# A change to a kernel

A Trainium2 kernel in raw Bass. Each change is traced through the code before it is run; then its result is given, and at the end why.

## The inputs

From the reference program:

~~~python
D_MODEL = 1024
BATCH = 1
SEQ = 1024
DEPTH = 1
GRID_W = 64
CTX_LEN = 256
RWKV_WIDTH = 512
RWKV_HEAD = 64
RWKV_HEADS = RWKV_WIDTH // RWKV_HEAD
DECAY_LORA = 32
AAA_LORA = 32
GATE_LORA = 96
DIFF_WIDTH = D_MODEL - RWKV_WIDTH
DIFF_HEAD = 64
DIFF_HEADS = DIFF_WIDTH // (2 * DIFF_HEAD)
D_FF = 2816
CONV_W = 3
Q_BLOCK = 128
ROPE_THETA = 10000.0
NORM_EPS = 1e-6
LN_X_EPS = 64e-5
SUBLN_EPS = 1e-5
ATTN_SCALE = DIFF_HEAD ** -0.5
RWKV_SPLITS = (RWKV_WIDTH, 2 * RWKV_WIDTH, 3 * RWKV_WIDTH,
               3 * RWKV_WIDTH + DECAY_LORA, 3 * RWKV_WIDTH + DECAY_LORA + AAA_LORA)
RWKV_COLS = 3 * RWKV_WIDTH + DECAY_LORA + AAA_LORA + GATE_LORA
DIFF_QK = DIFF_HEADS * 2 * DIFF_HEAD
DIFF_V = DIFF_HEADS * 2 * DIFF_HEAD
IN_COLS = RWKV_COLS + 2 * DIFF_QK + DIFF_V
DEPTH_2 = 2
N_META = 16
N_MIXERS = 2
N_CONV_LAYERS = (DEPTH_2 + 1) // 2
N_GLA_LAYERS = DEPTH_2 // 2
DN_ALPHA = (2 * DEPTH_2) ** 0.25
DN_BETA = (8 * DEPTH_2) ** -0.25
LN_EPS = 1e-5
RMS_EPS = 1e-6
def setup_inputs(seed=0):
    out = dict(first_inputs(seed))
    for name, value in second_inputs(seed + 1).items():
        if name != "x":
            out[name + "_2"] = value
    return out
def setup_inputs(seed=0):
    import zlib
    import numpy as np
    out = dict(_drawn_inputs(seed))
    spreads = {}
    factors = {'g_pre_mix': 2.872,
     'g_post_mix': 3.077,
     'g_pre_ffn': 2.941,
     'g_post_ffn': 3.453,
     'w2_fwd': 7.788,
     'a0_fwd': 8.0,
     'w2_bwd': 8.0,
     'a0_bwd': 8.0,
     'ln_x_w': 5.985,
     'ln_x_b': 8.0,
     'lam_k1': 3.397,
     'lam_q2': 8.0,
     'subln_w': 4.074,
     'ffn_conv_b': 4.678,
     'conv_b_in_2': 8.0,
     'conv_b_dw_2': 8.0,
     'conv_norm_g_2': 8.0,
     'conv_norm_b_2': 8.0,
     'conv_b_out_2': 3.739,
     'gla_b_a_2': 8.0,
     'gla_norm_g_2': 8.0}
    for name, (base, spread) in spreads.items():
        noise = np.random.default_rng([zlib.crc32(name.encode()), seed]).standard_normal(out[name].shape)
        drawn = base * np.exp(spread * noise) if base else spread * noise
        out[name] = jnp.asarray(drawn.astype(out[name].dtype))
    for name, factor in factors.items():
        out[name] = (out[name] * factor).astype(out[name].dtype)
    return out
~~~

## The kernel

This version passes the check below. Parts that the changes do not touch are left out, as marked.

~~~python
from contextlib import ExitStack
from concourse import mybir
F32 = mybir.dt.float32
F32R = mybir.dt.float32r
I32 = mybir.dt.int32
ALU = mybir.AluOpType
ACT = mybir.ActivationFunctionType
AX = mybir.AxisListType
P = 128
BANK = 512
D = 1024
KD = D // P
SEQ, CTX, META = 1024, 256, 16
RW, HEAD = 512, 64
LORA, GATE = 32, 96
DIFF = 512
RWKV_COLS = 3 * RW + 2 * LORA + GATE
FF = 2816
KF = FF // P
NT = SEQ // P
# ... lines 21 to 23 left out
LAM_INIT = 0.8 - 0.6
L2 = META + SEQ
DN_ALPHA = 4 ** 0.25
TAPS = 31
GK, GV = 128, 256
GH = 4
LEVELS = (1, 2, 4, 8, 16, 32, 64)
SLOT = KD * 512
class Core:
# ... lines 33 to 35 left out
        self.queue = {e: [] for e in self.NAMES}
# ... lines 37 to 39 left out
        self.held = {e: [] for e in self.NAMES}
        self.dma_count = {}
        self.dma_sems = {}
    def last(self, eng):
        return (self.done[eng], self.count[eng]) if self.count[eng] else None
    def waits(self, eng, after):
        need = []
        for item in after:
# ... lines 48 to 52 left out
            sem, value = item
            if self.waited[eng].get(id(sem), 0) < value:
                self.waited[eng][id(sem)] = value
                need.append((sem, value))
        return need
    def put(self, eng, step, *after, signal=True, loose=False):
        own = [] if (loose or eng == "pe") else [self.last(eng)]
        need = self.waits(eng, [*after, *own, *self.held[eng]])
        self.held[eng] = []
# ... lines 62 to 65 left out
    def dma(self, eng, name, out, in_, *after):
        if name not in self.dma_sems:
            self.dma_sems[name] = self.ctx.enter_context(self.nc.semaphore(f"dma_{name}"))
            self.dma_count[name] = 0
        self.dma_count[name] += 16
        sem = self.dma_sems[name]
        need = self.waits(eng, [*after, *(self.held[eng] if eng != "sp" else [])])
        self.queue[eng].append((need, lambda e: e.dma_start(out, in_), (sem, 16)))
        return (sem, self.dma_count[name])
    def everything(self):
        return [self.last(e) for e in ("pe", "dve", "act", "pool")]
    def new_phase(self):
        for e in ("pe", "dve", "act", "pool"):
            self.held[e] = self.held[e] + self.everything()
    def emit(self):
        tail = [(self.dma_sems[n], v) for n, v in self.dma_count.items()]
        block = self.ctx.enter_context(self.nc.Block())
        def run(name, eng):
            for need, step, inc in self.queue[name]:
                for sem, value in need:
                    eng.wait_ge(sem, value)
# ... lines 87 to 94 left out
        def _(eng):
            run("sp", eng)
            for sem, value in tail:
                eng.wait_ge(sem, value)
class Ring:
    def __init__(self, slots):
        self.slots, self.readers, self.at = slots, [[] for _ in slots], -1
    def take(self):
        self.at = (self.at + 1) % len(self.slots)
        return self.at, self.slots[self.at], list(self.readers[self.at])
    def read(self, index, *counts):
        self.readers[index] = list(counts)
class Arena:
    def __init__(self, tensor, cols):
        self.t, self.at, self.cols = tensor, 0, cols
    def take(self, n, **shape):
        n0, self.at = self.at, self.at + n
        assert self.at <= self.cols, (self.at, self.cols)
        return self.view(n0, n, **shape)
    def view(self, at, n, **shape):
        v = self.t[:, at:at + n]
        if shape:
            names = list(shape)
            v = v.rearrange("p (" + " ".join(names) + " rest) -> p " + " ".join(names) + " rest", **shape)
        return v
class Kernel:
    def __init__(self, nc, io, ctx):
        self.nc, self.io = nc, io
# ... lines 123 to 125 left out
        self.sb = Arena(ctx.enter_context(nc.sbuf_tensor("sbuf_all", [P, cols], F32)), cols)
        self.ps = ctx.enter_context(nc.psum_tensor("psum_all", [P, 8 * BANK], F32))
        self.banks(8)
    def banks(self, n, first=0):
        self.bank = Ring([self.ps[:, (first + i) * BANK:(first + i + 1) * BANK] for i in range(n)])
        for i in range(n):
            self.bank.readers[i] = self.c.everything()
    def mm(self, out, lhsT, rhs, start, stop, *after, signal=False):
        return self.c.put("pe", lambda e: e.matmul(out, lhsT, rhs, start=start, stop=stop, skip_group_check=True),
                          *after, signal=signal)
    def turn(self, out, in_, ident, *after, signal=False):
        return self.c.put("pe", lambda e: e.transpose(out, in_, ident), *after, signal=signal)
    def act(self, out, in_, func, *after, scale=1.0, bias=0.0, accum=None, loose=False):
        kw = {} if accum is None else {"accum_out": accum}
        return self.c.put("act", lambda e: e.activation(out, in_, func, bias=bias, scale=scale, **kw), *after,
                          loose=loose)
    def copy(self, eng, out, in_, *after, loose=False):
        if eng == "act":
            return self.act(out, in_, ACT.Copy, *after, loose=loose)
        return self.c.put(eng, lambda e: e.tensor_copy(out, in_), *after, loose=loose)
    def tt(self, out, a, b, op, *after, eng="dve", loose=False):
        return self.c.put(eng, lambda e: e.tensor_tensor(out, a, b, op), *after, loose=loose)
    def ts(self, out, a, s1, s2, op0, op1, *after, eng="dve", loose=False):
        if s2 is None:
            return self.c.put(eng, lambda e: e.tensor_scalar(out, a, s1, None, op0), *after, loose=loose)
        return self.c.put(eng, lambda e: e.tensor_scalar(out, a, s1, s2, op0, op1), *after, loose=loose)
    def stt(self, out, a, s, b, op0, op1, *after, loose=False):
        return self.c.put("dve", lambda e: e.scalar_tensor_tensor(out, a, s, b, op0, op1), *after, loose=loose)
    def recip(self, out, a, *after):
        return self.c.put("dve", lambda e: e.reciprocal(out, a), *after)
# ... lines 156 to 158 left out
        c, sb = self.c, self.sb
        self.ident = sb.take(P)
        self.ones = sb.take(P)
        self.zero = sb.view(42000, P)
        self.fill(self.zero, 0.0)
        ready = self.fill(self.ones, 1.0)
        def select(out, in_, pattern, base, mult, op, fill=0.0):
# ... lines 166 to 169 left out
        self.before, self.upto = sb.take(P), sb.take(P)
# ... lines 171 to 196 left out
        ready = self.copy("pool", self.heads, same[64])
        self.consts_ready = [ready]
        cols, rows = {}, []
        def vec(name, ap, n, width=P):
            rows.append((name, ap, n, width))
        io = self.io
# ... lines 203 to 238 left out
        total = sum(r[2] for r in rows if r)
# ... lines 240 to 242 left out
        at = group = 0
        batch = []
        self.col, self.par_at = {}, {}
# ... lines 246 to 264 left out
    def open_weights(self, slots=3):
# ... lines 266 to 268 left out
        self.weights = Ring([self.sb.view(self.w_at + i * SLOT, SLOT) for i in range(slots)])
        self.w_queue = []
    def load_block(self, parts):
        i, slot, free = self.weights.take()
        got = None
        for view, src in parts(slot):
            got = self.c.dma("sp", f"w{i}", view, src, free)
        return i, slot, got
    def w_block(self, w, c0, n, k0=0, k=KD):
        def parts(slot):
            view = slot[:, 0:k * n].rearrange("p (k n) -> p k n", n=n)
            yield view, w[k0 * P:(k0 + k) * P, c0:c0 + n].rearrange("(k p) n -> p k n", p=P)
        i, slot, got = self.load_block(parts)
        return i, slot[:, 0:k * n].rearrange("p (k n) -> p k n", n=n), got
# ... lines 283 to 285 left out
        self.mod = self.sb.take(48)
# ... lines 287 to 310 left out
    def rstd(self, out, ssq, n, eps, *after):
        t = self.ts(out, ssq, 1.0 / n, eps, ALU.mult, ALU.add, *after)
        t = self.act(out, out, ACT.Sqrt, t)
        return self.recip(out, out, t)
    def turn_rows(self, rows, tiles, emit, after, kt=KD):
        for j in range(kt):
            bi, bank, free = self.bank.take()
            for n, i in enumerate(tiles):
                t = self.turn(bank[:, n * P:(n + 1) * P], rows(i)[:, j * P:(j + 1) * P], self.ident,
                              after, free, self.consts_ready, signal=(n == len(tiles) - 1))
            self.bank.read(bi, emit(j, bank[:, 0:len(tiles) * P], t))
        return t
    def first_norm(self):
        c, sb = self.c, self.sb
        self.hT_at = sb.at
        self.hT = sb.take(KD * ALL, k=KD)
# ... lines 327 to 330 left out
        junk = sb.take(D)
# ... lines 332 to 334 left out
        got = [c.dma("act", f"rows{g}", raw[:, g, 0:n, :], src[:, i0:i0 + n, :]) for g, (src, i0, n, _) in enumerate(groups)]
        s = 0
        for g, (_, _, n, _) in enumerate(groups):
# ... lines 338 to 342 left out
        for g, (_, _, n, col) in enumerate(groups):
# ... lines 344 to 347 left out
            def emit(j, bank, t, col=col, n=n, scale=scale, shift=shift):
                out = self.hT[:, j, col:col + n * P]
                if j % 2:
                    return self.act(out, bank, ACT.Identity, t, self.mod_ready, scale=scale[:, j:j + 1],
                                    bias=shift[:, j:j + 1], loose=True)
                return self.ts(out, bank, scale[:, j:j + 1], shift[:, j:j + 1], ALU.mult, ALU.add, t,
                               self.mod_ready, loose=True)
            last = self.turn_rows(lambda i, g=g: raw[:, g, i, :], range(n), emit, t)
        sb.at = mark
        self.hT_ready = [c.last("act"), c.last("dve")]
        return last
    def dense(self, w, c0, n, rhs, spans, emit, after, kt=KD):
        wi, wt, got = self.w_block(w, c0, n, k=kt)
# ... lines 361 to 365 left out
    def product(self, lhs, rhs, spans, kt, m, after, emit):
        for s, (a, b) in enumerate(spans):
            bi, bank, free = self.bank.take()
            for k in range(kt):
                t = self.mm(bank[0:m, 0:b - a], lhs(k), rhs(k, a, b), k == 0, k == kt - 1, after, free,
                            signal=(k == kt - 1))
            self.bank.read(bi, emit(s, bank[0:m, 0:b - a], t))
    def attention(self):
        c, sb, io = self.c, self.sb, self.io
        self.yd_at = sb.at
        self.ydT = sb.take(4 * SEQ, h=4)
# ... lines 377 to 379 left out
        cos, sin, turn = sb.take(SEQ), sb.take(SEQ), sb.take(P)
# ... lines 381 to 383 left out
        hT = lambda k_, a, b: self.hT[:, k_, a:b]
        ready = self.hT_ready
# ... lines 386 to 406 left out
        wi, wv, got = self.w_block(io["w_in"][0], RWKV_COLS + 2 * DIFF, DIFF)
# ... lines 408 to 415 left out
        sb.at = rope_at
# ... lines 417 to 422 left out
        bi, bank, free = self.bank.take()
# ... lines 424 to 432 left out
        ssq = sb.take(32)
        o_rows = self.ydT.rearrange("p h (i e) -> p h i e", e=P)
        self.banks(2, first=6)
# ... lines 436 to 485 left out
        junk = sb.take(P)
        for n in range(len(work) + 1):
# ... lines 488 to 491 left out
                turns(n - 1, 4)
            if n < len(work):
                score(n, 1)
            if n:
                turns(n - 1, 8)
# ... lines 497 to 502 stand in the diff
        for h in range(4):
            for i in range(NT):
                o = o_rows[:, h, i, :]
                t = self.ts(o, o, ssq[:, h * NT + i:h * NT + i + 1], None, ALU.mult, ALU.bypass, r, loose=True)
            for g in range(2):
# ... lines 508 to 510 left out
                t2 = self.ts(yT[:, h, g * 512:(g + 1) * 512], bank, self.col["subln_w"], 1.0 - LAM_INIT, ALU.mult,
# ... lines 512 to 515 left out
        sb.at = self.yd_at
# ... lines 517 to 520 left out
    def rwkv_project(self):
        c, sb, io = self.c, self.sb, self.io
# ... lines 523 to 535 left out
        hT = lambda k_, a, b: self.hT[:, k_, a:b]
        rank = {}
        def evac(raw, free, m):
            def emit(s, bank, t):
                a, b = spans[s]
                return self.copy("act", raw[0:m, where[s]:where[s] + b - a], bank, t, free, loose=True)
            return emit
        def conv(dst, raw, taps, m, after, with_ctx=True):
# ... lines 544 to 549 left out
        for part, dst in enumerate((rk[:, :, 0], rk[:, :, 1], None)):
# ... lines 551 to 569 left out
        wi, w, got = self.w_block(io["w_in"][0], 3 * RW, 2 * LORA + GATE)
        for c0, m, name, dst in ((0, 2 * LORA, "lconv", self.wa), (2 * LORA, GATE, "gconv", self.gl)):
# ... lines 572 to 584 left out
        c, sb, io = self.c, self.sb, self.io
# ... lines 586 to 588 left out
        sb.at = self.w_at
        self.yacc = yacc = sb.take(NT * RW, i=NT)
        self.kk = sb.take(ALL)
        self.lora = sb.take(2 * RW, d=2)
        g2 = sb.take(RW)
        S = [sb.take(P) for _ in range(2)]
# ... lines 595 to 610 left out
        sb.at = self.hT_at
# ... lines 612 to 615 left out
        sb.at = self.rwkv_keep
# ... lines 617 to 704 left out
        for lo, dst, bias in ((0, lw, self.col["w0_fwd" if fwd else "w0_bwd"]), (LORA, aa, self.col["a0_fwd" if fwd else "a0_bwd"])):
# ... lines 706 to 749 left out
        bi, bank, free = self.bank.take()
# ... lines 751 to 761 left out
    def invert(self, g, chunks, st, fwd, j):
# ... lines 763 to 789 left out
        at = g["agbh"][:, :, 0:P]
        bi, bank, free = self.bank.take()
# ... lines 792 to 838 left out
        bi, bank, free = self.bank.take()
# ... lines 840 to 846 left out
        bi, bank, free = self.bank.take()
# ... lines 848 to 857 left out
        t2 = self.tt(two(g["N"]), two(bank[:, 256:512]), hb, ALU.mult, loose=True)
        self.bank.read(bi, t2)
        self.tt(two(g["M"]), ib, two(g["M"]), ALU.subtract)
        for ci, n in enumerate(chunks):
            N = g["N"][:, ci * P:(ci + 1) * P]
# ... lines 863 to 872 left out
    def chunk_step(self, g, ci, n, st, S, si, first, j, fwd, final):
# ... lines 874 to 876 left out
        M, N = g["M"][:, ci * P:(ci + 1) * P], g["N"][:, ci * P:(ci + 1) * P]
        ready = [g["t"], self.state_at]
# ... lines 879 to 910 left out
    def rwkv_output(self, yacc, bonus, g2, lora_ready):
        c, sb, io = self.c, self.sb, self.io
        c.new_phase()
        sb.at = self.hT_at
        yrT_at = sb.at
        self.yrT = sb.take(4 * SEQ, j=4)
        lnw, lnb = sb.take(RW), sb.take(RW)
        stat = sb.take(128)
        sq = self.sb.t[:, self.rwkv_keep + 200:self.rwkv_keep + 200 + 4096]
        got = [c.dma("act", "lnx", t, io[n].partition_broadcast(P)[:, 0, :], c.everything()) for n, t in (("ln_x_w", lnw), ("ln_x_b", lnb))]
        y = yacc.rearrange("p i (h f) -> p (i h) f", f=HEAD)
        s3 = sq.rearrange("p (g f) -> p g f", f=HEAD)
        mean, var = stat[:, 0:64], stat[:, 64:128]
# ... lines 924 to 931 left out
        row = lambda x: x.unsqueeze(1).broadcast_to([P, NT, RW])
# ... lines 933 to 948 left out
        self.yr_ready = [c.last("act"), c.last("dve")]
    def gate_row(self, out, col, gain):
        c = self.c
        for half in range(2):
            bi, bank, free = self.bank.take()
            for j in range(4):
                jj = 4 * half + j
                t = self.stt(self.diag[:, j * P:(j + 1) * P], self.ident, col[:, jj:jj + 1],
                             gain[:, jj:jj + 1].broadcast_to([P, P]), ALU.mult, ALU.mult, c.last("pe"), c.last("act"))
            t = self.mm(bank, self.ones, self.diag, True, True, t, free, signal=True)
# ... lines 959 to 975 stand in the diff
        return self.tt(x[:, i, :], x[:, i, :], y[:, i, :], ALU.add)
    def mix_out(self):
        c, sb, io = self.c, self.sb, self.io
# ... lines 979 to 1034 stand in the diff
            pads = [self.fill(raw[:, n:n + 1], 0.0) for n in (0, SEQ + 1)]
        h2T = lambda k, a, b: self.h2T[:, k, a:b]
        w_up = io["w_up"][0]
        def conv(out, raw, tile):
            taps = [self.col[f"fconv{t}"][:, tile:tile + 1] for t in range(3)]
            self.ts(out, raw[:, 1:1 + SEQ], taps[1], self.col["ffn_conv_b"][:, tile:tile + 1], ALU.mult, ALU.add,
# ... lines 1041 to 1043 left out
        for blk in range(KF // 2):
            def parts(slot, blk=blk):
                v = slot.rearrange("p (k n) -> p k n", n=512)
                src = lambda c0: w_up[:, c0:c0 + 256].rearrange("(k p) n -> p k n", p=P)
                yield v[:, :, 0:256], src(blk * 256)
                yield v[:, :, 256:512], src(FF + blk * 256)
            wi, slot, got = self.load_block(parts)
            w = slot.rearrange("p (k n) -> p k n", n=512)
            for half in range(2):
                tile = 2 * blk + half
                for gate, dst in ((0, cv), (1, cg)):
                    ri, raw, free = raws.take()
                    c0 = 256 * gate + P * half
                    self.product(lambda k: w[:, k, c0:c0 + P], h2T, [(0, 512), (512, 1024)], KD, P, [got, self.h2_ready],
                                 lambda s, bank, t: self.copy("act", raw[:, 1 + s * 512:1 + (s + 1) * 512], bank, t, free, loose=True))
# ... lines 1059 to 1162 stand in the diff
            self.ts(o, glu[:, 0:L2], dw(j), self.col["conv_b_dw"][:, j:j + 1], ALU.mult, ALU.add)
# ... lines 1164 to 1228 stand in the diff
        for n in range(2):
            c.put("dve", lambda e, n=n: e.bn_stats(st[:, 6 * n:6 * n + 6], r[:, n * 512:(n + 1) * 512]), c.last("act"))
        c.put("dve", lambda e: e.bn_aggr(st[:, 12:14], st[:, 0:12]))
        self.ts(st[:, 14:15], st[:, 13:14], 1e-5, None, ALU.add, ALU.bypass)
        t = self.act(st[:, 14:15], st[:, 14:15], ACT.Sqrt, c.last("dve"))
        self.recip(st[:, 15:16], st[:, 14:15], t)
        self.ts(r, r, st[:, 12:13], st[:, 15:16], ALU.subtract, ALU.mult)
        self.tt(r, r, grow[0:m, :], ALU.mult)
        return self.tt(r, r, lrow[0:m, :], ALU.add)
    def gla(self):
        c, sb, io = self.c, self.sb, self.io
        NCH = 9
        LP = NCH * P
# ... lines 1242 to 1255 stand in the diff
            pad = self.fill(t[:, :, L2:LP], 0.0)
        gw = c.dma("act", "gla_a2", wa2[0:16, :], io["gla_w_a2_2"][0], c.everything())
        w_in = io["gla_w_in_2"][0]
        SP = self.spans2
        for c0, dst, scale in ((0, q, GK ** -0.5), (512, k, 1.0)):
            self.dense(w_in, c0, 512, h1T, SP, lambda j, s, bank, t: self.act(
                dst[:, j, SP[s][0]:SP[s][1]], bank, ACT.Copy, t, scale=scale, loose=True), self.h1_ready)
        for n in range(2):
            wi, w, got = self.w_block(w_in, 1024 + n * 512, 512)
# ... lines 1265 to 1272 left out
        wi, w, got = self.w_block(w_in, 3072, 16)
# ... lines 1274 to 1278 left out
        A = sb.view(self.w_at + 3 * SLOT - LP, LP, i=NCH)
# ... lines 1280 to 1282 left out
        pad = self.fill(A, 0.0)
        ba = self.col["gla_b_a"]
        for h in range(GH):
            for s, (x, y) in enumerate(SP):
# ... lines 1287 to 1289 left out
                t2 = self.ts(b[:, h, x:y], bk, ba[:, h:h + 1], 0.0, ALU.add, ALU.min, t)
# ... lines 1291 to 1298 left out
        take = lambda n: sb.view(sb2, n)
        e_, qx = take(LP), sb.view(sb2 + LP, LP)
        kx, S = sb.view(sb2 + 2 * LP, LP), [sb.view(sb2 + 3 * LP + n * GV, GV) for n in range(2)]
# ... lines 1302 to 1304 left out
        junk = sb.view(sb2 + 5 * LP + 2 * GV + NCH * GV + 64, GV)
        assert 7 * LP + 3 * GV + NCH * GV + 64 <= self.w_slots * SLOT
        oT = lambda kk: (q if kk % 2 == 0 else k)[:, kk // 2, :]
        blocks = lambda x, m: x.rearrange("p (n j) -> p n j", j=2 * m)
        self.fill(qx, 0.0)
        pad = self.fill(kx, 0.0)
# ... lines 1311 to 1386 left out
        for blk in range(2):
            wi, w, got = self.w_block(w_in, 2048 + blk * 512, 512)
            for j in range(4):
                jj = 4 * blk + j
                gi, gbuf, gfree = sg.take()
                def emit(s, bank, t):
                    x, y = SP[s]
                    t = self.act(gbuf[:, x:y], bank, ACT.Silu, t, gfree, loose=True)
                    u = self.tt(oT(jj)[:, x:y], oT(jj)[:, x:y], gbuf[:, x:y], ALU.mult, t, loose=True)
                    sg.read(gi, u)
                    return t
# ... lines 1398 to 1404 stand in the diff
        c.dma("act", "rows3", x, self.h1_dram, c.everything())
        c.dma("act", "rows3", grow, io["post_ln_g_2"][1:2].partition_broadcast(P)[:, 0, :])
        got = c.dma("act", "rows3", lrow, io["post_ln_b_2"][1:2].partition_broadcast(P)[:, 0, :])
# ... lines 1408 to 1418 stand in the diff
        k = Kernel(nc, io, ctx)
        MARKS.append(('constants', len(k.c.queue['pe'])))
        k.constants()
        k.open_weights()
        MARKS.append(('modulation', len(k.c.queue['pe'])))
# ... lines 1424 to 1447 left out
def rope_tables():
    import numpy as np
    pairs = HEAD // 4
    row = np.repeat(np.arange(SEQ // 64, dtype=np.float32), 64)
    col = np.tile(np.arange(64, dtype=np.float32), SEQ // 64)
    inv = (np.float32(10000.0) ** (-np.arange(pairs, dtype=np.float32) / np.float32(pairs))).astype(np.float32)
    ang = np.concatenate([row[:, None] * inv, col[:, None] * inv], axis=-1)
    turn = np.zeros((P, P), np.float32)
# ... lines 1456 to 1467 left out
    arrays, io = {}, {}
# ... lines 1469 to 1472 left out
        io[name] = nc.dram_tensor(f"in_{name}", a.shape, mybir.dt.from_np(a.dtype), kind="ExternalInput").ap()
# ... lines 1474 to 1477 left out
~~~

## The check

Each version is built for the chip and then run in the instruction-level simulator with its race detector on. The run must end, and the outputs must be finite and agree with the reference within bounds. A version can fail by a data race, a semaphore race, a deadlock, NaN or inf, wrong values, a read of memory that it has not written, or a refusal by the build. The simulator fills memory that was never written with NaN and refuses most reads of bytes that still belong to an earlier tile.

## Change 1, to the kernel above

~~~diff
--- before.py
+++ after.py
@@ -497,6 +497,8 @@
                 weigh(n - 1)
             if n < len(work):
                 combine(n)
+            if n % 4 == 2:
+                self.mod_blocks([4 + n // 4])
         r = self.rstd(ssq, ssq, P, 1e-5, c.last("act"))
         self.banks(8)
         yT = q
@@ -959,17 +961,19 @@
             t = self.act(out[:, half * 512:(half + 1) * 512], bank, ACT.Copy, t)
             self.bank.read(bi, t)
         return t
-    def rows_product(self, lhs, w_dram, tiles, evac, ready, rows=None):
+    def rows_product(self, lhs, w_dram, tiles, evac, finish, ready, rows=None):
         c = self.c
-        for n in range(2):
-            wi, w, got = self.w_block(w_dram, n * 512, 512)
-            for i in range(tiles):
-                m = P if rows is None else rows(i)
+        halves = [self.w_block(w_dram, n * 512, 512) for n in range(2)]
+        for i in range(tiles):
+            m = P if rows is None else rows(i)
+            for n, (wi, w, got) in enumerate(halves):
                 bi, bank, free = self.bank.take()
                 for k in range(KD):
-                    t = self.mm(bank[0:m, :], lhs(k, i), w[:, k, :], k == 0, k == KD - 1, got, free, ready,
+                    t = self.mm(bank[0:m, :], lhs(k, i), w[:, k, :], k == 0, k == KD - 1, got, free, ready(i),
                                 signal=(k == KD - 1))
-                self.bank.read(bi, evac(n, i, bank, t))
+                self.bank.read(bi, evac(n, i, bank[0:m, :], t))
+            finish(i)
+        for wi, _, _ in halves:
             self.weights.read(wi, c.last("pe"))
     def post_norm(self, y, x, ssq, row, i, ready):
         self.stt(y[:, i, :], y[:, i, :], ssq[:, i:i + 1], row, ALU.mult, ALU.mult, ready)
@@ -979,56 +983,67 @@
         c.new_phase()
         for i in range(self.w_slots):
             self.weights.read(i, *c.everything())
-        self.yrT_keep = self.yrT
         sb.at = self.hT_at + 4 * SEQ
         ydT = sb.take(4 * SEQ, h=4)
         back = c.dma("act", "load_yd", ydT, self.yd_dram, c.everything(), self.yd_spilled)
-        y, x = sb.take(NT * D, i=NT), sb.take(NT * D, i=NT)
+        self.h2T_at = self.hT_at + KF * L2
+        y = sb.take(NT * D, i=NT)
         row1 = sb.take(D)
         self.diag = sb.take(512)
         ssq = sb.take(3 * NT)
         junk = sb.take(512)
-        gotx = c.dma("act", "load_x", x, io["x"][0].rearrange("(i p) d -> p i d", p=P))
-        self.mod_blocks(range(4, 12))
-        self.gate_row(row1, self.mod[:, 16:24], self.col["g_post_mix"])
+        gs2 = sb.take(KD)
+        xs = Ring([sb.take(D) for _ in range(3)])
+        assert sb.at <= self.h2T_at
+        x_dram = io["x"][0].rearrange("(i p) d -> p i d", p=P)
+        loaded = {}
+        def load(i):
+            xi, xr, free = xs.take()
+            loaded[i] = xi, xr, c.dma("act", f"load_x{xi}", xr, x_dram[:, i, :], free)
+        for i in range(3):
+            load(i)
+        row_t = self.gate_row(row1, self.mod[:, 16:24], self.col["g_post_mix"])
+        self.stt(gs2, self.mod[:, 32:40], 1.0, self.col["g_pre_ffn"], ALU.add, ALU.mult)
+        sh2 = self.mod[:, 24:32]
+        self.h2T = sb.view(self.h2T_at, KD * SEQ, k=KD)
+        self.x1_dram = self.nc.dram_tensor("x1_spill", (P, NT, D), F32).ap()
         def evac(n, i, bank, t):
             a = self.copy("dve", y[:, i, n * 512:(n + 1) * 512], bank, t, loose=True)
-            b = self.act(junk, y[:, i, n * 512:(n + 1) * 512], ACT.Square, a, accum=ssq[:, n * NT + i:n * NT + i + 1])
-            return a, b
-        yT = lambda k, i: (self.yrT if k < 4 else ydT)[:, k % 4, i * P:(i + 1) * P]
-        wrap = lambda n, i, bank, t: list(evac(n, i, bank, t))
-        self.rows_product(yT, io["w_out"][0], NT, wrap, [self.yr_ready, back])
-        total = ssq[:, 2 * NT:3 * NT]
-        self.tt(total, ssq[:, 0:NT], ssq[:, NT:2 * NT], ALU.add, c.last("act"))
-        self.rstd(total, total, D, 1e-6)
-        for i in range(NT):
-            t = self.post_norm(y, x, total, row1, i, [gotx])
-            sq = self.act(y[:, i, :], x[:, i, :], ACT.Square, t, accum=ssq[:, i:i + 1])
-        self.x1_dram = self.nc.dram_tensor("x1_spill", (P, NT, D), F32).ap()
-        self.x1_spilled = c.dma("act", "spill_x1", self.x1_dram, x, t)
-        r = self.rstd(ssq[:, 0:NT], ssq[:, 0:NT], D, 1e-6, sq)
-        for i in range(NT):
-            t = self.ts(y[:, i, :], x[:, i, :], ssq[:, i:i + 1], None, ALU.mult, ALU.bypass, r, loose=True)
-        gs2 = sb.take(KD)
-        self.stt(gs2, self.mod[:, 32:40], 1.0, self.col["g_pre_ffn"], ALU.add, ALU.mult)
-        self.h2T = sb.view(self.hT_at, KD * SEQ, k=KD)
-        sh2 = self.mod[:, 24:32]
-        before = [c.last("pe"), c.last("dve")]
-        for g in range(2):
-            def emit(j, bank, t, g=g):
+            self.act(junk, y[:, i, n * 512:(n + 1) * 512], ACT.Square, a, accum=ssq[:, n * NT + i:n * NT + i + 1])
+            return a
+        def finish(i):
+            r = ssq[:, 2 * NT + i:2 * NT + i + 1]
+            self.tt(r, ssq[:, i:i + 1], ssq[:, NT + i:NT + i + 1], ALU.add, c.last("act"))
+            self.rstd(r, r, D, 1e-6)
+            self.stt(y[:, i, :], y[:, i, :], r, row1, ALU.mult, ALU.mult, row_t)
+            xi, x, gotx = loaded[i]
+            t = self.tt(x, x, y[:, i, :], ALU.add, gotx)
+            self.x1_spilled = c.dma("sp", "spill_x1", self.x1_dram[:, i, :], x, t)
+            t = self.act(y[:, i, :], x, ACT.Square, t, accum=r)
+            self.rstd(r, r, D, 1e-6, t)
+            t = self.ts(y[:, i, :], x, r, None, ALU.mult, ALU.bypass)
+            xs.read(xi, t, self.x1_spilled)
+            if i + 3 < NT:
+                load(i + 3)
+            if i % 4 != 3:
+                return
+            g = i // 4
+            def emit(j, bank, t):
                 out = self.h2T[:, j, g * 512:(g + 1) * 512]
                 if j % 2:
-                    return self.act(out, bank, ACT.Identity, t, before, scale=gs2[:, j:j + 1], bias=sh2[:, j:j + 1], loose=True)
-                return self.ts(out, bank, gs2[:, j:j + 1], sh2[:, j:j + 1], ALU.mult, ALU.add, t, before, loose=True)
-            self.turn_rows(lambda i: y[:, i, :], range(4 * g, 4 * g + 4), emit, t)
+                    return self.act(out, bank, ACT.Identity, t, scale=gs2[:, j:j + 1], bias=sh2[:, j:j + 1], loose=True)
+                return self.ts(out, bank, gs2[:, j:j + 1], sh2[:, j:j + 1], ALU.mult, ALU.add, t, loose=True)
+            self.turn_rows(lambda n: y[:, n, :], range(4 * g, 4 * g + 4), emit, t)
+        yT = lambda k, i: (self.yrT if k < 4 else ydT)[:, k % 4, i * P:(i + 1) * P]
+        self.rows_product(yT, io["w_out"][0], NT, evac, finish, lambda i: [self.yr_ready, back])
         self.h2_ready = [c.last("act"), c.last("dve")]
     def mlp(self):
         c, sb, io = self.c, self.sb, self.io
         c.new_phase()
-        for e in ("pe", "dve", "act", "pool"):
-            c.held[e].append(self.x1_spilled)
-        sb.at = self.hT_at + KD * SEQ
-        hid = sb.take(KF * SEQ, k=KF)
+        sb.at = self.hT_at
+        hid = sb.take(KF * L2, k=KF)
+        assert sb.at <= self.h2T_at
+        sb.at = self.h2T_at + KD * SEQ
         raws = Ring([sb.take(SEQ + 2) for _ in range(2)])
         cv, cg = sb.take(SEQ), sb.take(SEQ)
         for raw in raws.slots:
@@ -1059,104 +1074,142 @@
                     t = conv(dst, raw, tile + gate * KF)
                     raws.read(ri, t)
                 t = self.act(cg, cg, ACT.Silu, t)
-                t = self.tt(hid[:, tile, :], cv, cg, ALU.mult, t)
+                t = self.tt(hid[:, tile, META:L2], cv, cg, ALU.mult, t)
             self.weights.read(wi, c.last("pe"))
-        y = self.h2T_rows = sb.view(self.hT_at, NT * D, i=NT)
-        ssq = cv[:, 0:3 * NT]
-        junk = cg[:, 0:512]
+        y = sb.view(self.h2T_at, NT * D, i=NT)
         up_done = c.everything()
-        for n in range(2):
-            held = [self.bank.take() for _ in range(NT)]
-            for k0 in range(0, KF, KD):
-                kn = min(KD, KF - k0)
-                wi, w, got = self.w_block(io["w_down"][0], n * 512, 512, k0=k0, k=kn)
-                for i in range(NT):
-                    bi, bank, free = held[i]
-                    for k in range(kn):
-                        t = self.mm(bank, hid[:, k0 + k, i * P:(i + 1) * P], w[:, k, :], k0 + k == 0, k0 + k == KF - 1,
-                                    got, free, up_done, signal=(k == kn - 1))
-                    if k0 + kn == KF:
-                        a = self.copy("dve", y[:, i, n * 512:(n + 1) * 512], bank, t, loose=True)
-                        b = self.act(junk, y[:, i, n * 512:(n + 1) * 512], ACT.Square, a, accum=ssq[:, n * NT + i:n * NT + i + 1])
-                        self.bank.read(bi, a, b)
-                self.weights.read(wi, c.last("pe"))
         c.new_phase()
-        sb.at = self.hT_at + KD * SEQ
-        x = sb.take(NT * D, i=NT)
-        row2 = sb.take(D)
-        self.diag = sb.take(512)
-        hT2 = sb.take(KD * L2, k=KD)
-        back = c.dma("act", "load_x1", x, self.x1_dram, c.everything())
-        total = ssq[:, 2 * NT:3 * NT]
-        self.tt(total, ssq[:, 0:NT], ssq[:, NT:2 * NT], ALU.add)
-        self.rstd(total, total, D, 1e-6)
-        self.gate_row(row2, self.mod[:, 40:48], self.col["g_post_ffn"])
+        sb.at = self.h2T_at + KD * SEQ
+        xt = Ring([sb.take(D) for _ in range(2)])
+        row2, small = sb.take(D), sb.take(D)
+        ssq, junk = small[:, 0:3 * NT], small[:, 32:32 + 512]
+        self.diag = xt.slots[0][:, 0:512]
+        meta = xt.slots[1]
+        row_t = self.gate_row(row2, self.mod[:, 40:48], self.col["g_post_ffn"])
+        xt.read(0, c.last("pe"))
+        self.hcT = hid[:, 0:KD, :]
+        self.x2_dram = self.nc.dram_tensor("x2_spill", (P, NT, D), F32).ap()
+        def evac(n, i, bank, t):
+            a = self.copy("dve", y[:, i, n * 512:(n + 1) * 512], bank, t, loose=True)
+            self.act(junk, y[:, i, n * 512:(n + 1) * 512], ACT.Square, a, accum=ssq[:, n * NT + i:n * NT + i + 1])
+            return a
+        def load(i):
+            xi, x, free = xt.take()
+            return xi, x, c.dma("sp", f"load_x1_{xi}", x, self.x1_dram[:, i, :], free, self.x1_spilled, up_done)
+        held = [self.bank.take() for _ in range(NT)]
+        for k0 in range(0, KF, KD):
+            kn = min(KD, KF - k0)
+            wi, w, got = self.w_block(io["w_down"][0], 0, 512, k0=k0, k=kn)
+            for i in range(NT):
+                bi, bank, free = held[i]
+                for k in range(kn):
+                    t = self.mm(bank, hid[:, k0 + k, META + i * P:META + (i + 1) * P], w[:, k, :], k0 + k == 0, k0 + k == KF - 1,
+                                got, free, signal=(k == kn - 1))
+                if k0 + kn == KF:
+                    self.bank.read(bi, evac(0, i, bank, t))
+            self.weights.read(wi, c.last("pe"))
+        blocks = [(k0, *self.w_block(io["w_down"][0], 512, 512, k0=k0, k=min(KD, KF - k0))) for k0 in range(0, KF, KD)]
+        gm = c.dma("sp", "load_meta", meta[0:META, :], io["meta_2"], up_done)
+        pend = None
+        def finish(i, xi, x, back):
+            r = ssq[:, 2 * NT + i:2 * NT + i + 1]
+            self.tt(r, ssq[:, i:i + 1], ssq[:, NT + i:NT + i + 1], ALU.add, c.last("act"))
+            self.rstd(r, r, D, 1e-6)
+            self.stt(y[:, i, :], y[:, i, :], r, row2, ALU.mult, ALU.mult, row_t)
+            t = self.tt(x, x, y[:, i, :], ALU.add, back)
+            self.x2_spilled = c.dma("sp", "spill_x2", self.x2_dram[:, i, :], x, t)
+            return t
+        def turn_tile(i, xi, x, t):
+            self.turn_tile(self.hcT, META + i * P, x, P, t, down[i])
+            xt.read(xi, c.last("pe"), self.x2_spilled)
+        down = {}
+        t_meta = None
         for i in range(NT):
-            t = self.post_norm(y, x, total, row2, i, [back, c.last("act")])
-        self.x2_dram = self.nc.dram_tensor("x2_spill", (P, NT, D), F32).ap()
-        self.x2_spilled = c.dma("act", "spill_x2", self.x2_dram, x, t)
-        meta = sb.take(D)
-        gm = c.dma("act", "load_meta", meta[0:META, :], io["meta_2"], c.everything())
-        self.hcT, self.hcT_ready = hT2, self.turn_both(hT2, x, meta, [t, gm])
-        self.hcT_end = sb.at
-    def turn_both(self, out, x, meta, ready):
-        c = self.c
-        for j in range(KD):
-            if j % 4 == 0:
-                bi, bank, free = self.bank.take()
-            t = self.turn(bank[:, j % 4 * META:(j % 4 + 1) * META], meta[0:META, j * P:(j + 1) * P],
-                          self.ident[0:META, 0:META], ready, free, signal=True)
-            if j % 4 == 3:
-                t = self.copy("dve", out[:, j - 3:j + 1, 0:META], bank[:, 0:4 * META].rearrange("p (k t) -> p k t", k=4), t)
-                self.bank.read(bi, t)
-        for g in range(2):
-            self.turn_rows(lambda i: x[:, i, :], range(4 * g, 4 * g + 4),
-                           lambda j, bank, t: self.copy("act" if j % 2 else "dve", out[:, j, META + g * 512:META + (g + 1) * 512],
-                                                        bank, t, loose=True), ready)
-        return [c.last("act"), c.last("dve")]
+            bi, bank, free = self.bank.take()
+            for k0, wi, w, got in blocks:
+                for k in range(w.shape[1]):
+                    t = self.mm(bank, hid[:, k0 + k, META + i * P:META + (i + 1) * P], w[:, k, :], k0 + k == 0, k0 + k == KF - 1,
+                                got, free, signal=(k0 + k == KF - 1))
+            down[i] = t
+            self.bank.read(bi, evac(1, i, bank, t))
+            if i == 0:
+                self.turn_tile(self.hcT, 0, meta, META, gm, None)
+                xt.read(1, c.last("pe"))
+            if pend:
+                turn_tile(*pend)
+            xi, x, back = load(i)
+            pend = (i, xi, x, finish(i, xi, x, back))
+        turn_tile(*pend)
+        for _, wi, _, _ in blocks:
+            self.weights.read(wi, down[NT - 1])
+        self.hcT_ready = [c.last("act"), c.last("dve")]
+    def turn_tile(self, out, col, rows, m, *after):
+        for half in range(2):
+            bi, bank, free = self.bank.take()
+            for j in range(4):
+                t = self.turn(bank[:, j * m:(j + 1) * m], rows[0:m, (4 * half + j) * P:(4 * half + j + 1) * P],
+                              self.ident[0:m, 0:m], free, *after, signal=(j == 3))
+            self.bank.read(bi, self.copy("act" if half else "dve", out[:, 4 * half:4 * half + 4, col:col + m],
+                                         bank[:, 0:4 * m].rearrange("p (k t) -> p k t", k=4), t, *after, loose=True))
     def conformer(self):
         c, sb, io = self.c, self.sb, self.io
         SP = self.spans2 = [(0, 352), (352, 696), (696, L2)]
-        lo = self.hT_at
-        conv = sb.view(lo, KD * L2, k=KD)
         c.new_phase()
         for e in ("pe", "dve", "act", "pool"):
             c.held[e].append(self.x2_spilled)
-        sb.at = self.hcT_end
-        zs = sb.take(KD * L2, k=KD)
-        sb.at = lo + KD * L2
-        glus = Ring([sb.take(L2 + TAPS - 1) for _ in range(2)])
-        sig = [sb.take(L2) for _ in range(2)]
-        assert sb.at <= self.hT_at + 2 * KD * SEQ + D + 512
+        before = [*c.everything(), self.x2_spilled]
+        sb.at = self.hT_at + KD * L2
+        conv, zs = sb.take(KD * L2, k=KD), sb.take(KD * L2, k=KD)
+        glu_at = sb.at
+        glus = Ring([sb.take(L2 + TAPS - 1) for _ in range(3)])
+        sig = Ring([sb.take(L2) for _ in range(2)])
+        xs = Ring([sb.take(D) for _ in range(3)])
+        brow, grow, lrow = (sb.take(D) for _ in range(3))
+        self.ln_stat = sb.take(64)
+        x2_row = lambda i: (io["meta_2"], META) if i == NT else (self.x2_dram[:, i, :], P)
+        loaded = {}
+        def load(i, *after):
+            xi, x, free = xs.take()
+            src, m = x2_row(i)
+            loaded[i] = xi, x, c.dma("act", f"load_x2_{xi}", x[0:m, :], src, free, *after)
+        c.dma("act", "rows2", brow, io["conv_b_out_2"].partition_broadcast(P)[:, 0, :], before)
+        c.dma("act", "rows2", grow, io["post_ln_g_2"][0:1].partition_broadcast(P)[:, 0, :])
+        rows_got = c.dma("act", "rows2", lrow, io["post_ln_b_2"][0:1].partition_broadcast(P)[:, 0, :])
+        for i in range(3):
+            load(i, before)
         for g in glus.slots:
             pad = self.fill(g[:, 0:TAPS - 1], 0.0)
         hT = lambda k, a, b: self.hcT[:, k, a:b]
         w_in = io["conv_w_in_2"][0]
         b_in = self.col["conv_b_in"]
         dw = lambda r: self.col["dw_a"][:, r:r + 1] if r < 124 else self.col["dw_b"][:, r - 124:r - 123]
-        for j in range(KD):
-            def parts(slot, j=j):
-                v = slot[:, 0:KD * 384].rearrange("p (k n) -> p k n", n=384)
-                for part in range(3):
-                    c0 = (1, 0, 2)[part] * D + j * P
+        self.banks(5)
+        held = [self.ps[:, (5 + s) * BANK:(5 + s) * BANK + b - a] for s, (a, b) in enumerate(SP)]
+        conv_done = {}
+        def channel_sum(k):
+            for s, (a, b) in enumerate(SP):
+                t = self.mm(held[s], self.ones, conv[:, k, a:b], k == 0, k == KD - 1, conv_done[k], signal=True)
+            return t
+        def glu_conv(j):
+            def parts(slot):
+                v = slot[:, 0:KD * 256].rearrange("p (k n) -> p k n", n=256)
+                for part in range(2):
+                    c0 = (1 - part) * D + j * P
                     yield v[:, :, part * P:(part + 1) * P], w_in[:, c0:c0 + P].rearrange("(k p) n -> p k n", p=P)
             wi, slot, got = self.load_block(parts)
-            w = slot[:, 0:KD * 384].rearrange("p (k n) -> p k n", n=384)
-            s1 = sig[j % 2]
+            w = slot[:, 0:KD * 256].rearrange("p (k n) -> p k n", n=256)
+            si, s1, sfree = sig.take()
             gi, glu, gfree = glus.take()
             def gate(s, bank, t):
                 a, b = SP[s]
-                return self.act(s1[:, a:b], bank, ACT.Sigmoid, t, c.last("dve"), bias=b_in[:, 8 + j:9 + j])
+                return self.act(s1[:, a:b], bank, ACT.Sigmoid, t, sfree, bias=b_in[:, 8 + j:9 + j])
             def value(s, bank, t):
                 a, b = SP[s]
-                return self.stt(glu[:, TAPS - 1 + a:TAPS - 1 + b], bank, b_in[:, j:j + 1], s1[:, a:b], ALU.add, ALU.mult, t,
-                                c.last("act"), gfree, pad)
-            def zgate(s, bank, t):
-                a, b = SP[s]
-                out = zs[:, j, a:b]
-                t = self.act(out, bank, ACT.Sigmoid, t, bias=b_in[:, 16 + j:17 + j])
-                return self.stt(out, bank, b_in[:, 16 + j:17 + j], out, ALU.add, ALU.mult, t)
-            for part, emit in enumerate((gate, value, zgate)):
+                t = self.stt(glu[:, TAPS - 1 + a:TAPS - 1 + b], bank, b_in[:, j:j + 1], s1[:, a:b], ALU.add, ALU.mult, t,
+                             c.last("act"), gfree, pad, loose=True)
+                sig.read(si, t)
+                return t
+            for part, emit in enumerate((gate, value)):
                 self.product(lambda k: w[:, k, part * P:(part + 1) * P], hT, SP, KD, P, [got, self.hcT_ready], emit)
             self.weights.read(wi, c.last("pe"))
             o = conv[:, j, :]
@@ -1164,65 +1217,80 @@
             for tap in range(1, TAPS):
                 t = self.stt(o, glu[:, tap:tap + L2], dw(tap * KD + j), o, ALU.mult, ALU.add)
             glus.read(gi, t)
-        mean, sq = sig, glus.slots
-        def channel_sum(src, out, ready_of):
-            held = [self.bank.take() for _ in SP]
+            conv_done[j] = t
+        zw = {}
+        def z_gate(j):
+            if j % 2 == 0:
+                zw[0] = self.w_block(w_in, 2 * D + j * P, 256)
+            wi, w, got = zw[0]
+            def zgate(s, bank, t):
+                a, b = SP[s]
+                return self.act(zs[:, j, a:b], bank, ACT.Silu, t, bias=b_in[:, 16 + j:17 + j], loose=True)
+            self.product(lambda k: w[:, k, (j % 2) * P:(j % 2 + 1) * P], hT, SP, KD, P, [got], zgate)
+            if j % 2:
+                self.weights.read(wi, c.last("pe"))
+        for j in range(KD):
+            glu_conv(j)
+            if 2 <= j < 7:
+                z_gate(j - 2)
+            if j > 2:
+                channel_sum(j - 3)
+        for j in range(5, KD):
+            z_gate(j)
+        for k in range(5, KD):
+            mean_done = channel_sum(k)
+        mean, rs = sig.slots
+        sq = sb.view(glu_at, KD * 352, k=KD)
+        h_done = c.last("pe")
+        span_ready, sq_read = [], None
+        wide = lambda row, a, b: row[:, a:b].unsqueeze(1).broadcast_to([P, KD, b - a])
+        for s, (a, b) in enumerate(SP):
+            t = self.act(mean[:, a:b], held[s], ACT.Copy, mean_done, c.last("dve"), scale=1.0 / D)
+            o = conv[:, :, a:b]
+            t = self.tt(o, o, wide(mean, a, b), ALU.subtract, t)
+            t = self.act(sq[:, :, 0:b - a], o, ACT.Square, t, sq_read)
             for k in range(KD):
-                r = ready_of(k)
-                for (a, b), (bi, bank, free) in zip(SP, held):
-                    t = self.mm(bank[:, 0:b - a], self.ones, src(k)[:, a:b], k == 0, k == KD - 1, r, free, signal=True)
-                self.sum_read = t
-            for (a, b), (bi, bank, free) in zip(SP, held):
-                tt = self.act(out[:, a:b], bank[:, 0:b - a], ACT.Copy, t, scale=1.0 / D)
-                self.bank.read(bi, tt)
-            return tt
-        t = c.last("dve")
-        m_t = channel_sum(lambda k: conv[:, k, :], mean[0], lambda k: t)
-        sqs = [None, None]
-        def centred(k):
-            o = conv[:, k, :]
-            t = self.tt(o, o, mean[0], ALU.subtract, m_t, c.last("pe"))
-            t = self.act(sq[k % 2][:, 0:L2], o, ACT.Square, t, sqs[k % 2], loose=True)
-            sqs[(k + 1) % 2] = c.last("pe")
-            return t
-        v_t = channel_sum(lambda k: sq[k % 2][:, 0:L2], mean[1], centred)
-        self.ts(mean[1], mean[1], 1e-5, None, ALU.add, ALU.bypass, v_t)
-        self.act(mean[1], mean[1], ACT.Sqrt, c.last("dve"))
-        self.recip(mean[1], mean[1], c.last("act"))
-        for k in range(KD):
-            o = conv[:, k, :]
-            t = self.tt(o, o, mean[1], ALU.mult)
-            self.act(o, o, ACT.Silu, t, scale=self.col["conv_norm_g"][:, k:k + 1], bias=self.col["conv_norm_b"][:, k:k + 1], loose=True)
-        for k in range(KD):
-            o = conv[:, k, :]
-            ready = self.tt(o, o, zs[:, k, :], ALU.mult, c.last("act"))
-        c.new_phase()
-        sb.at = lo + KD * L2
-        x = sb.take(NT * D, i=NT)
-        meta, brow, grow, lrow = (sb.take(D) for _ in range(4))
-        self.ln_stat = sb.take(64)
-        self.h1T = sb.take(KD * L2, k=KD)
-        self.h1T_end = sb.at
-        e = c.everything()
-        c.dma("act", "rows2", x, self.x2_dram, e)
-        c.dma("act", "rows2", meta[0:META, :], io["meta_2"])
-        c.dma("act", "rows2", brow, io["conv_b_out_2"].partition_broadcast(P)[:, 0, :])
-        c.dma("act", "rows2", grow, io["post_ln_g_2"][0:1].partition_broadcast(P)[:, 0, :])
-        got = c.dma("act", "rows2", lrow, io["post_ln_b_2"][0:1].partition_broadcast(P)[:, 0, :])
-        for i in range(NT):
-            self.stt(x[:, i, :], x[:, i, :], DN_ALPHA, brow, ALU.mult, ALU.add, got, loose=True)
-        self.stt(meta[0:META, :], meta[0:META, :], DN_ALPHA, brow[0:META, :], ALU.mult, ALU.add, got)
-        row = lambda i: x[:, i, :] if i < NT else meta[0:META, :]
+                t2 = self.mm(held[s], self.ones, sq[:, k, 0:b - a], k == 0, k == KD - 1, t, signal=(k == KD - 1))
+            sq_read = t2
+            self.ts(rs[:, a:b], held[s], 1.0 / D, 1e-5, ALU.mult, ALU.add, t2)
+            t = self.act(rs[:, a:b], rs[:, a:b], ACT.Sqrt, c.last("dve"))
+            self.recip(rs[:, a:b], rs[:, a:b], t)
+            t = self.tt(o, o, wide(rs, a, b), ALU.mult)
+            for k in range(KD):
+                t = self.act(conv[:, k, a:b], conv[:, k, a:b], ACT.Silu, t, scale=self.col["conv_norm_g"][:, k:k + 1],
+                             bias=self.col["conv_norm_b"][:, k:k + 1], loose=True)
+            span_ready.append(self.tt(o, o, zs[:, :, a:b], ALU.mult, t))
+        self.h1T = sb.view(self.hT_at, KD * L2, k=KD)
+        self.h1_dram = self.nc.dram_tensor("h1_spill", (P, NT, D), F32).ap()
+        pend = []
         def evac(n, i, bank, t):
-            r = row(i)[:, n * 512:(n + 1) * 512]
-            return self.tt(r, r, bank[0:META, :] if i == NT else bank, ALU.add, t)
+            xi, x, gotx = loaded[i]
+            r = x[0:bank.shape[0], n * 512:(n + 1) * 512]
+            self.stt(r, r, DN_ALPHA, brow[0:bank.shape[0], n * 512:(n + 1) * 512], ALU.mult, ALU.add, gotx, rows_got)
+            return self.tt(r, r, bank, ALU.add, t)
+        def turn_last():
+            i, xi, x, t = pend.pop()
+            m = META if i == NT else P
+            self.turn_tile(self.h1T, 0 if i == NT else META + i * P, x, m, t, h_done)
+            xs.read(xi, c.last("pe"), self.h1_spilled if i < NT else None)
+            if i + 3 <= NT:
+                load(i + 3)
+        def finish(i):
+            xi, x, _ = loaded[i]
+            m = META if i == NT else P
+            t = self.layer_norm(x[0:m, :], grow, lrow, m)
+            if i < NT:
+                self.h1_spilled = c.dma("sp", "spill_h1", self.h1_dram[:, i, :], x, t)
+            if pend:
+                turn_last()
+            pend.append((i, xi, x, t))
         self.rows_product(lambda k, i: conv[:, k, META + i * P:META + (i + 1) * P] if i < NT else conv[:, k, 0:META],
-                          io["conv_w_out_2"][0], NT + 1, evac, [ready], rows=lambda i: P if i < NT else META)
-        for i in range(NT + 1):
-            t = self.layer_norm(row(i), grow, lrow, P if i < NT else META)
-        self.h1_dram = self.nc.dram_tensor("h1_spill", (P, NT, D), F32).ap()
-        self.h1_spilled = c.dma("act", "spill_h1", self.h1_dram, x, t)
-        self.h1_ready = self.turn_both(self.h1T, x, meta, [t])
+                          io["conv_w_out_2"][0], NT + 1, evac, finish,
+                          lambda i: [span_ready[0 if i == NT else next(s for s, (a, b) in enumerate(SP) if b >= META + (i + 1) * P)]],
+                          rows=lambda i: P if i < NT else META)
+        turn_last()
+        self.h1_ready = [c.last("act"), c.last("dve")]
+        self.banks(8)
     def layer_norm(self, r, grow, lrow, m):
         c = self.c
         st = self.ln_stat[0:m]
@@ -1242,14 +1310,11 @@
         c.new_phase()
         for e in ("pe", "dve", "act", "pool"):
             c.held[e].append(self.h1_spilled)
-        sb.at = self.hT_at
-        limit = self.h1T_end - KD * L2
+        sb.at = self.hT_at + KD * L2
         q, k = sb.take(GH * LP, h=GH), sb.take(GH * LP, h=GH)
         v = sb.take(NCH * D, i=NCH)
         a1 = sb.take(L2)
         wa2 = sb.take(512)
-        assert sb.at <= limit
-        sb.at = self.h1T_end
         b = sb.take(GH * LP, h=GH)
         h1T = lambda kk, x, y: self.h1T[:, kk, x:y]
         for t in (q, k, b):
@@ -1398,7 +1463,7 @@
                 self.product(lambda kk: w[:, kk, j * P:(j + 1) * P], h1T, SP, KD, P, [got], emit)
             self.weights.read(wi, c.last("pe"))
         ready = c.last("dve")
-        sb.at = self.hT_at + 2 * GH * LP
+        sb.at = self.hT_at + KD * L2 + 2 * GH * LP
         x = sb.take(NT * D, i=NT)
         grow, lrow = sb.take(D), sb.take(D)
         self.ln_stat = sb.take(64)
@@ -1408,11 +1473,11 @@
         def evac(n, i, bank, t):
             r = x[:, i, n * 512:(n + 1) * 512]
             return self.stt(r, r, DN_ALPHA, bank, ALU.mult, ALU.add, t, got)
-        self.rows_product(lambda kk, i: oT(kk)[:, META + i * P:META + (i + 1) * P], io["gla_w_out_2"][0], NT, evac, [ready])
         out = io["out"][0].rearrange("(i p) d -> p i d", p=P)
-        for i in range(NT):
+        def finish(i):
             t = self.layer_norm(x[:, i, :], grow, lrow, P)
             c.dma("sp", "out", out[:, i, :], x[:, i, :], t)
+        self.rows_product(lambda kk, i: oT(kk)[:, META + i * P:META + (i + 1) * P], io["gla_w_out_2"][0], NT, evac, finish, lambda i: [ready])
 MARKS = []
 def build(nc, io, stop=None, debug=None):
     with ExitStack() as ctx:
~~~

### Trace

1. The diff in order.
   - Attention: calls `mod_blocks([4 + n // 4])` when `n % 4 == 2`.
   - `rows_product`: holds both weight halves, loops over tiles, adds `finish(i)`.
   - `mix_out`: x goes through a 3-slot ring `xs` with semaphores `load_x0..2`. Spills go per tile on `sp` under `spill_x1`. `h2T` moves to `hT_at + KF*L2`.
   - `mlp`: `hid` moves to `hT_at` with 1040 columns per tile, and the held `x1_spilled` lines go. The second down half is interleaved with a 2-slot ring `xt`, `spill_x2`, and `turn_tile` writing `hcT` over `hid`.
   - `conformer`: held banks 5 to 7, rings of three, per-span statistics, `spill_h1` per tile, `h1T` at `hT_at`.
   - `gla`: addresses shift by `KD*L2`, and the output goes through `finish`.

2. Modulation blocks. If `work` has 4 heads times 8 query blocks, n runs 0 to 32 and the call fires at 2, 6, ..., 30, giving blocks 4 to 11, the set that `range(4, 12)` had. The body of `mod_blocks` and the building of `work` are left out. `mix_out` begins with `c.new_phase()`, so its compute reads of `self.mod` follow compute work issued before.

3. `rows_product` slots. Two slots are held. The first DMA of each half waits on the slot's readers, and `self.weights.read(wi, c.last("pe"))` follows the loop. No later half is needed inside the loop, so no cycle forms here.

4. `mix_out` space, in float columns from `hT_at`. yrT and ydT take 8192, y another 8192 (16384), row1 1024 (17408), diag 512 (17920), ssq 24 (17944), junk 512 (18456), gs2 8 (18464). The three x slots span 18464 to 21536. `h2T_at` is 22*1040 = 22880, so the assertion holds and h2T is disjoint from x.

5. Can the wait in `load(i + 3)` be met by another spill's increments? Spill i sets `spill_x1` to 16(i+1). `load(i + 3)` sits on the act queue with that wait. The next tile's Square is behind it on act, and `finish(i+1)` starts with a tensor_tensor that waits `c.last("act")`. Spill i+1 therefore follows the passed wait. At i=0 the wait is 16, at i=4 it is 80, and this closes for i up to 4.

6. Spills 5, 6 and 7 have no load behind them, since `i + 3 < NT` fails. They read slots 2, 0 and 1. Their final count is 128, kept in `self.x1_spilled`. Who waits on it next?
   - `c.new_phase()` in `mlp` adds only `everything()`, which is pe, dve, act and pool.
   - The removed loop `c.held[e].append(self.x1_spilled)` was the wait that carried the spill.
   - The next printed user is `load(i)` in the down phase, after all of `hid` is written.

7. What does `mlp` write over those slots? `hid` starts at `hT_at`, and tile t covers 1040t to 1040t+1039, of which the DVE writes `META:L2`. Tile 17 covers 17680 to 18719, meeting slot 0 (18464 to 19487), where spill 6 reads. Tiles 18 and 19 meet slots 0, 1 and 2, and tile 20 (20800 to 21839) meets slot 2. The write is `self.tt(hid[:, tile, META:L2], cv, cg, ALU.mult, t)`. Its waits reach act, dve, pe and the weight DMAs.

8. Do the weight loads close it? They are issued on `sp` after the spills, and PE waits for their semaphores. The Trainium skill's page "DMA: Bandwidth & Descriptors" states that completion is not FIFO per issuing engine and that two DMAs through the same engine are not ordered. For a later completion, an earlier descriptor on one queue of one SDMA engine has finished reading, but nothing orders the 16 engines against each other. A wait on `w{i}` is thus not a wait on `spill_x1`. The likely time gap is long, since tile 17 comes in block 8, but no printed semaphore edge exists. The suspicion stands: spill reads of x1 are unordered against DVE writes of `hid`.

9. The rest of the up phase. `raws`, cv and cg lie beyond `h2T_at + 8192`, away from x. The row y at `h2T_at` replaces h2T after `c.new_phase()`, with all up products in `everything()`. That closes.

10. Down half 1 and `hcT`. Transposes of tile i write `hid` rows 0 to 7, columns META+128i onward, with `down[i]` in the waits. Products of tile i+1 read other columns, and META columns 0 to 15 hold no `hid` data. `turn_tile` carries the wait into the copies. This closes.

11. The `xt` ring. sp order is load 0, spill 0, load 1, spill 1, load 2. Load 2 takes slot 0 and waits `spill_x2 >= 16`, the count recorded after tile 0. By then spill 1 may be in flight on the same semaphore. The same skill page warns that two DMAs in flight on one semaphore let the count fill early. For a middle trip i=4, the wait is 48 with spill 3 already issued to bring it to 64. This is a second suspicion, of the semaphore kind, and comes later than step 7's write.

12. Conformer banks. `self.banks(5)` leaves 5, 6 and 7 to `held`, with spans of 352, 344 and 344 columns, each under 512. Ring banks 0 to 4 start with readers `everything()`. For the held banks, PE holds `everything()` from `c.new_phase()`. In the span loop, the square sum into `held[s]` waits on the Square, which follows the mean copy on act through the DVE subtract. That is ordered.

13. `sq` over the glu ring: 8*352 = 2816 columns against 3*1070 = 3210, after all taps on DVE. It fits.

14. `spill_h1`. `finish(i)` spills first and then `turn_last` records the newer count, so the wait covers all issued spills. The act Sqrt of the next tile's norm stands behind that load's wait, and the next spill depends on it through the reciprocal. This closes. `h1T` overwrites `hcT` only with `h_done` in the waits.

15. `gla`. Keeping `h1_spilled` in the held lists covers its buffers, and starting at `hT_at + KD*L2` spares `h1T`. The space total cannot be formed from the printed lines.

16. Weighing. The first unordered pair met is x1 spills 6, 7 and 5 reading SBUF against `hid` tiles 17 to 20, left open by the removed held wait. The `spill_x2` count in step 11 follows it. A detector that takes one issuing queue as ordered could let both by. The forecast is a data race reported in `mlp`.

Verdict before the run: it fails with a data race (chance of passing: 32 in 100).

### Result

The version passed the check.

## Why change 1 passed

A near version failed with a data race:

~~~text
RaceCondition: Single-core race (core 0)
WRITE(sbuf_all) without proper synchronization with prior op READ(sbuf_all) which is PE instruction #8121, but this WRITE is only synchronized with PE instructions through #8112. The current op is SDMA packets on HWDGE queue of SP (qSPDynamicHW) engines 0,1,2,3,4,5,6,7,8,9,10,11,12,13,14,15 (#104 on engine 0).
Prior Instruction I-9692 :  PE Matmult wait:S[done_act]>=1110 out=[dt.float32@psum_all_set+2048:[[4096, 128], [1, 344]]] in=[dt.float32@sbuf_all_set+16073:[[53200, 128], [1, 344]], dt.float32@sbuf_all_set+11529:[[53200, 128], [1, 128]]] start_tensor_calc=True stop_tensor_calc=False tile_size=(128, 128) tile_position=(0, 0) 
[cut]
~~~

From that version to this one:

~~~diff
--- before.py
+++ after.py
@@ -1221,12 +1221,12 @@
         zw = {}
         def z_gate(j):
-            if j % 4 == 0:
-                zw[0] = self.w_block(w_in, 2 * D + j * P, 512)
+            if j % 2 == 0:
+                zw[0] = self.w_block(w_in, 2 * D + j * P, 256)
             wi, w, got = zw[0]
             def zgate(s, bank, t):
                 a, b = SP[s]
                 return self.act(zs[:, j, a:b], bank, ACT.Silu, t, bias=b_in[:, 16 + j:17 + j], loose=True)
-            self.product(lambda k: w[:, k, (j % 4) * P:(j % 4 + 1) * P], hT, SP, KD, P, [got], zgate)
-            if j % 4 == 3:
+            self.product(lambda k: w[:, k, (j % 2) * P:(j % 2 + 1) * P], hT, SP, KD, P, [got], zgate)
+            if j % 2:
                 self.weights.read(wi, c.last("pe"))
         for j in range(KD):
~~~

The easiest place to break is the weight ring in `conformer`, three slots by the default `slots=3`, with `k.open_weights()` called without an argument. `Ring.take` hands out the recorded readers, so a slot still in use must not come round before `self.weights.read(wi, c.last("pe"))`.

Here `z_gate(0)` takes slot s, `glu_conv(3)` takes s+1, then `z_gate(1)` finishes and records its reads. `glu_conv(4)` takes s+2, and `z_gate(2)` takes s with the right readers. Only one other take ever falls inside a held pair: `glu_conv(3)`, `glu_conv(5)` or `glu_conv(7)`, and none for the last pair.

In the near version, one block served j = 0 to 3. `glu_conv(3)`, `(4)` and `(5)` fell between its take and its release, so `(5)` received s again with stale readers. The message fits: an SP DMA write into `sbuf_all` was synchronized with PE through #8112, while #8121 still reads. That matmul writes 344 columns at PSUM column 2048, bank 4 of the five-bank ring, so it is a product and not a channel sum; likely it is a z-gate product. The rule comes from `Ring` in the code: fewer than three takes while a slot is held.

The trace in hindsight. The forecast was wrong. Step 8 misused its own page statement. It granted that, on one queue of one SDMA engine, a later completion means the earlier descriptor has finished reading, then dismissed this because 16 engines are independent. Spill and weight load are both on `sp` with 128 partitions outermost, so by the skill page each uses all 16 engines, and the full count on `w{i}` covers every engine. The spill only reads SBUF, and the `hid` write follows that count through PE and act. That orders the pair, so steps 6, 7 and 16 fall as a finding.

Step 11's shared `spill_x2` count stands in the passing version: `load(2)` waits for 16 with spill 1 already issued. By the same rule step 11 falls too: spill 1 waits for tile 1's add, that add waits for load 1's full count, and load 1 follows spill 0 on `sp` over the same 16 engines, so spill 0 is complete before spill 1 is issued, and the conformer waits for the final `x2_spilled` count before it reads the spilled rows. The run reported nothing; the effect on a chip was not measured.

No step visited `if j % 2 == 0:` in `z_gate`. Step 3 counted slots only for `rows_product`. Counting takes against three slots would have shown the tight place and that it closes.

To carry over. When a change holds a ring slot across several calls, count the takes between its take and its recorded release against the ring's size. For an SBUF read by an earlier DMA, check whether a later DMA on the same queue and the same engines is waited at its full count before calling the overwrite unordered.
